# A change to a kernel

A Trainium2 kernel in Tile. Each change is traced through the code before it is run; then its result is given, and at the end why.

## The inputs

From the reference program:

~~~python
D_MODEL = 1024
BATCH = 1
SEQ = 512
DEPTH = 1
D_MIX = 2 * D_MODEL
N_GROUPS_MIX = 4
GROUP_W = D_MIX // N_GROUPS_MIX
HEAD_DIM = 64
Q_BLOCK = 128
EPS = 1e-6
NEG_INF = -1e30
TINY = 1e-30
FOX_HEADS = GROUP_W // HEAD_DIM
FOX_F_BIAS_INIT = 2.0
SSM_HEADS = GROUP_W // HEAD_DIM
SSM_STATE = 128
SSM_GROUPS = 2
SSM_CONV = 4
SSM_CHUNK = 128
SSM_CONV_DIM = GROUP_W + 2 * SSM_GROUPS * SSM_STATE
DT_MIN = 1e-3
DT_MAX = 1e-1
NSA_HEADS = GROUP_W // HEAD_DIM
NSA_KV_HEADS = 2
NSA_REP = NSA_HEADS // NSA_KV_HEADS
NSA_KV_W = NSA_KV_HEADS * HEAD_DIM
CMP_BLOCK = 32
CMP_STRIDE = 16
CMP_HIDDEN = 2 * HEAD_DIM
SEL_BLOCK = 64
SEL_TOPK = 16
WINDOW = 512
SEL_FORCE = 1e9
MEM_TOKENS = 256
MEM_HEADS = 4
MEM_HEAD_DIM = GROUP_W // MEM_HEADS
REL_BUCKETS = 32
REL_MAX_DIST = 128
FOX_COLS = 4 * GROUP_W + FOX_HEADS
SSM_COLS = GROUP_W + SSM_CONV_DIM + SSM_HEADS
NSA_COLS = 2 * GROUP_W + 6 * NSA_KV_W + 3 * NSA_HEADS
MEM_COLS = 2 * GROUP_W
_drawn_inputs = setup_inputs
def setup_inputs(seed: int = 0) -> dict:
    key = jax.random.key(seed)
    ks = jax.random.split(key, 20)
    f32 = jnp.float32
    def nrm(k, shape, scale):
        return scale * jax.random.normal(k, shape, f32)
    dt = jnp.exp(jax.random.uniform(ks[7], (DEPTH, SSM_HEADS), f32, math.log(DT_MIN), math.log(DT_MAX)))
    return {
        'x': nrm(ks[0], (BATCH, SEQ, D_MODEL), 1.0),
        'mem': nrm(ks[1], (BATCH, MEM_TOKENS, D_MODEL), 1.0),
        'norm_g': 1.0 + nrm(ks[2], (DEPTH, D_MODEL), 0.02),
        'w_in': nrm(ks[3], (DEPTH, D_MODEL, IN_COLS), D_MODEL ** -0.5),
        'fox_f_bias': FOX_F_BIAS_INIT + nrm(ks[4], (DEPTH, FOX_HEADS), 0.5),
        'ssm_conv_w': nrm(ks[5], (DEPTH, SSM_CONV, SSM_CONV_DIM), SSM_CONV ** -0.5),
        'ssm_conv_b': nrm(ks[6], (DEPTH, SSM_CONV_DIM), 0.02),
        'ssm_dt_bias': dt + jnp.log(-jnp.expm1(-dt)),
        'ssm_a_log': jnp.log(jax.random.uniform(ks[8], (DEPTH, SSM_HEADS), f32, 1.0, 16.0)),
        'ssm_d': 1.0 + nrm(ks[9], (DEPTH, SSM_HEADS), 0.1),
        'ssm_norm_g': 1.0 + nrm(ks[10], (DEPTH, GROUP_W), 0.02),
        'nsa_cmp_pe': nrm(ks[11], (DEPTH, 2, CMP_BLOCK, HEAD_DIM), 0.02),
        'nsa_cmp_w1': nrm(ks[12], (DEPTH, 2, CMP_BLOCK * HEAD_DIM, CMP_HIDDEN), (CMP_BLOCK * HEAD_DIM) ** -0.5),
        'nsa_cmp_w2': nrm(ks[13], (DEPTH, 2, CMP_HIDDEN, HEAD_DIM), CMP_HIDDEN ** -0.5),
        'rel_bias_table': nrm(ks[14], (REL_BUCKETS, NSA_HEADS), 0.5),
        'mem_norm_g': 1.0 + nrm(ks[15], (DEPTH, D_MODEL), 0.02),
        'w_mem_kv': nrm(ks[16], (DEPTH, D_MODEL, 2 * GROUP_W), D_MODEL ** -0.5),
        'w_out': nrm(ks[17], (DEPTH, D_MIX, D_MODEL), D_MIX ** -0.5),
        'final_norm_g': 1.0 + nrm(ks[18], (D_MODEL,), 0.02),
    }
def setup_inputs(seed=0):
    import zlib
    import numpy as np
    out = dict(_drawn_inputs(seed))
    spreads = {}
    factors = {'norm_g': 4.187,
     'ssm_conv_b': 30.344,
     'ssm_norm_g': 47.416,
     'nsa_cmp_pe': 37.022,
     'rel_bias_table': 3.498,
     'mem_norm_g': 8.0,
     'final_norm_g': 8.477,
     'ssm_d': 8.0}
    for name, (base, spread) in spreads.items():
        noise = np.random.default_rng([zlib.crc32(name.encode()), seed]).standard_normal(out[name].shape)
        drawn = base * np.exp(spread * noise) if base else spread * noise
        out[name] = __import__('jax').numpy.asarray(drawn.astype(out[name].dtype))
    for name, factor in factors.items():
        out[name] = (out[name] * factor).astype(out[name].dtype)
    return out
~~~

## The kernel

This version passes the check below. Parts that the changes do not touch are left out, as marked.

~~~python
import math
from contextlib import ExitStack
import numpy as np
import concourse.bass as bass
import concourse.tile as tile
from concourse import mybir
from concourse._compat import with_exitstack
FT = mybir.dt.float32
FR = mybir.dt.float32r
BF = mybir.dt.bfloat16
AF = mybir.ActivationFunctionType
OP = mybir.AluOpType
S, D, M = 512, 1024, 256
KT = D // 128
BIG = 1e30
EPS = 1e-6
BTW = 528
RVW = 656
WARM = 14
QF, QM, QN, QS = 70e3, 50e3, 130e3, 8e3
FOX, SSM, NSA, MEM = 0, 2056, 3600, 5416
ORDER = (
    [("bv", i) for i in range(4)] + [("bc", i) for i in range(3)]
    + [("fq", 0), ("fk", 0), ("fq", 1), ("fk", 1), ("fg", 0), ("fq", 2), ("fk", 2), ("fg", 1),
       ("fq", 3), ("fk", 3), ("fg", 2), ("fg", 3)]
    + [("mk", i) for i in range(4)] + [("mv", i) for i in range(4)] + [("mq", 0)]
    + [("mq", 1), ("mg", 0), ("mq", 2), ("mg", 1), ("mq", 3), ("mg", 2), ("mg", 3)]
    + [("kc", 0), ("vc", 0), ("ks", 0), ("kw", 0), ("nq", 0)]
    + [("nq", 1), ("ng", 0), ("wo0", 0), ("wo0", 1), ("wo0", 2), ("wo0", 3), ("wo3", 0), ("wo3", 1), ("nq", 2), ("ng", 1), ("wo3", 2), ("wo3", 3), ("nq", 3),
       ("ng", 2), ("ng", 3)]
    + [("xb", i) for i in range(8)]
    + [("z", i) for i in range(4)]
    + [("wo2", i) for i in range(4)]
    + [("wo1", i) for i in range(4)]
)
class Sched:
    def __init__(self, ready):
        self.ready = ready
        self.todo = []
        self.done = set()
        self.clock = 0.0
        self.vec = 0.0
        self.spent = 0.0
    def add(self, key, gen):
        self.todo.append((key, gen))
    def fill(self, force=False):
        if not self.todo or not (force or self.ready(self.todo[0][0])):
            return False
        key, gen = self.todo[0]
# ... lines 50 to 53 left out
        except StopIteration:
            self.todo.pop(0)
            self.done.add(key)
        return True
    def need(self, key):
        while key not in self.done:
            self.fill(True)
    def wait(self, lat):
        t = self.clock + lat
        while self.clock < t:
            if not self.fill():
                self.clock = t
    def ran(self, pe, vec, lat):
        self.clock += pe
        self.vec = max(self.vec, self.clock) + vec
        return self.vec + lat
    def pipeline(self, steps, stages, depth, weight, quota):
        n = len(stages)
        at = [0] * n
        due = {}
        total = sum(weight(x) for x in steps)
        base, seen = self.spent, 0.0
        while at[-1] < len(steps):
            best = None
            for k in range(n - 1, -1, -1):
                i = at[k]
                if i >= len(steps) or (k and i >= at[k - 1]) or (k == 0 and i - at[-1] >= depth):
                    continue
                t = due.get((k, i), 0.0)
                if t <= self.clock:
                    best = (t, k, i)
                    break
                if best is None or t < best[0]:
                    best = (t, k, i)
            t, k, i = best
            if t > self.clock:
                if self.fill():
                    continue
                self.clock = t
            if k == 0:
                while self.spent - base < quota * seen / total and self.fill():
                    pass
                seen += weight(steps[i])
            r = stages[k](steps[i])
            due[k + 1, i] = self.ran(*r)
            at[k] += 1
@with_exitstack
def block_kernel(ctx, tc, I, out, dbg=None):
    nc = tc.nc
    V, A, P, T = nc.vector, nc.scalar, nc.gpsimd, nc.tensor
    NG = 52
    sb = ctx.enter_context(tc.tile_pool(name="sb", bufs=1))
    ps = ctx.enter_context(tc.tile_pool(name="ps", bufs=8, space=bass.MemoryType.PSUM))
    dr = ctx.enter_context(tc.tile_pool(name="dr", bufs=1, space=bass.MemoryType.DRAM))
    ctx.enter_context(tc.manual_schedule())
    def G(name, dt=FT, w=512, p=128):
        return sb.tile([p, w], dt, name=name, tag="g", bufs=NG)
    def B4(name, shape, dt=FT):
        return sb.tile(shape, dt, name=name, tag="b4", bufs=8)
    def C1(name, shape, dt=FT):
        return sb.tile(shape, dt, name=name)
    def SM(name, w):
        return sb.tile([128, w], FT, name=name, tag="sm", bufs=20)
    def MD(name, w):
        return sb.tile([128, w], FT, name=name, tag="md", bufs=6)
    def PS(name):
        return ps.tile([128, 512], FT, name=name, tag="ps", bufs=8)
    raw, wh, wl, state = {}, {}, {}, {"load": 0, "split": 0, "next": 0}
    def load(n):
        while state["load"] < min(n, len(ORDER)):
            i = state["load"]
            raw[i] = sb.tile([128, 1024], FT, name="raw", bufs=2)
            nc.sync.dma_start(out=raw[i], in_=I["wst"][i])
            state["load"] += 1
    def split(n):
        while state["split"] < min(n, len(ORDER)):
            i = state["split"]
            load(i + 1)
            wh[i] = sb.tile([128, 1024], FR, name="wh", bufs=4)
            wl[i] = sb.tile([128, 1024], FR, name="wl", bufs=4)
            A.activation(wh[i], raw[i], AF.Copy)
            P.tensor_tensor(out=wl[i], in0=raw[i], in1=wh[i].bitcast(FT), op=OP.subtract)
            del raw[i]
            state["split"] += 1
    def get(key):
        i = state["next"]
        assert ORDER[i] == key, (ORDER[i], key)
        state["next"] += 1
        split(i + 3)
        load(i + 5)
        return wh.pop(i), wl.pop(i)
    vec = C1("vec", [128, 120])
    nc.sync.dma_start(out=vec, in_=I["vec"])
    xt = [G(f"xt{k}") for k in range(KT)]
    for k in range(KT):
        nc.sync.dma_start(out=xt[k], in_=I["xT"][:, k, :])
        if k in (0, 2):
            load(k // 2 + 1)
    xn = [B4("xn", [128, D]) for t in range(4)]
    for t in range(4):
        nc.sync.dma_start(out=xn[t], in_=I["xn"][t])
    cst = C1("cst", [128, 788])
    nc.sync.dma_start(out=cst, in_=I["cst"])
    ident, U, cmask, ind = cst[:, 0:128], cst[:, 128:256], cst[:, 256:768], cst[:, 768:776]
    m4, cgi = cst[0:64, 776:780], cst[0:64, 780:788]
    v_ng, v_mg = vec[:, 0:8], vec[:, 8:16]
    v_cw, v_cb = vec[:, 16:48], vec[:, 48:56]
    v_d, v_sg = vec[:, 56:60], vec[:, 60:64]
    v_pe = vec[:, 64:96]
    v_fd, v_al = vec[:, 96:112], vec[:, 112:120]
# ... lines 164 to 167 left out
    def rsq(src, n, scale, name):
        v = SM(name + "v", n)
        V.tensor_scalar(out=v, in0=src, scalar1=scale, scalar2=EPS, op0=OP.mult, op1=OP.add)
        r = SM(name + "r", n)
        P.tensor_tensor(out=r, in0=v, in1=nhalf[:, :n], op=OP.pow)
        return r
    def bcast_rows(p, r, n, c0=0):
        for t in range(n):
            T.matmul(p[:, t * 128:(t + 1) * 128], r[:, c0 + t:c0 + t + 1].to_broadcast([128, 128]), ident,
                     start=True, stop=True)
    def three(out_, a, b, first, last, n):
        pairs = ((a[0], b[0]), (a[0], b[1]), (a[1], b[0]))
        for i, (x, y) in enumerate(pairs):
            T.matmul(out_, x, y, start=first and i == 0, stop=last and i == 2)
    warm = G("warm", BF)
    V.memset(warm, 0.0)
    pw = PS("pw")
    for i in range(WARM):
        T.matmul(pw, warm[:, :128], warm, start=True, stop=True)
    fv = [G(f"fv{t}") for t in range(4)]
    nv = C1("nv", [128, 4, 296])
    uh, ul, hh, hl = [], [], [], []
    for k in range(KT):
        uh.append(G("uh", FR))
        A.activation(uh[k], xt[k], AF.Copy, scale=v_ng[:, k:k + 1])
        ul.append(G("ul", FR))
        V.scalar_tensor_tensor(out=ul[k], in0=xt[k], scalar=v_ng[:, k:k + 1], in1=uh[k].bitcast(FT),
                               op0=OP.mult, op1=OP.subtract)
        if k % 2:
            split(min(k // 2 + 1, 2))
    ss = SM("ss", 4)
    for t in range(4):
        A.activation(xn[t], xn[t], AF.Square, accum_out=ss[:, t:t + 1])
    rx = rsq(ss, 4, 1.0 / D, "rx")
    def proj_b(name, n, per, width):
        pb = [PS("pb") for t in range(4)]
        for i in range(n):
            h_, l_ = get((name, i))
            ks_ = range(i * per, min((i + 1) * per, KT))
            for x, w_ in (("h", h_), ("l", l_)):
                for k in ks_:
                    cs = slice((k - i * per) * width, (k - i * per + 1) * width)
                    for t in range(4):
                        tk = slice(t * 128, (t + 1) * 128)
                        if x == "h":
                            T.matmul(pb[t][:, :width], uh[k][:, tk], w_[:, cs], start=k == 0, stop=False)
                            T.matmul(pb[t][:, :width], ul[k][:, tk], w_[:, cs], start=False, stop=False)
                        else:
                            T.matmul(pb[t][:, :width], uh[k][:, tk], w_[:, cs], start=False, stop=k == KT - 1)
            if name == "bc" and i == 0:
                norm_x()
        return pb
    def norm_x():
        pr = PS("pr")
        bcast_rows(pr, rx, 4)
        for k in range(KT):
            V.scalar_tensor_tensor(out=xt[k], in0=xt[k], scalar=v_ng[:, k:k + 1], in1=pr, op0=OP.mult, op1=OP.mult)
            hh.append(G("hh", FR))
            A.activation(hh[k], xt[k], AF.Copy)
            hl.append(G("hl", FR))
            P.tensor_tensor(out=hl[k], in0=xt[k], in1=hh[k].bitcast(FT), op=OP.subtract)
    def scaled(t, out_, in_):
        if t % 2:
            A.activation(out_, in_, AF.Copy, scale=rx[:, t:t + 1])
        else:
            V.tensor_scalar(out=out_, in0=in_, scalar1=rx[:, t:t + 1], scalar2=None, op0=OP.mult)
    pb = proj_b("bv", 4, 2, 512)
    for t in range(4):
        scaled(t, fv[t], pb[t])
    mt = [G("mt") for _ in range(4)]
    for i in range(4):
        nc.sync.dma_start(out=mt[i].rearrange("p (k m) -> p k m", k=2), in_=I["memT"][:, 2 * i:2 * i + 2, :])
    mn = [B4("mn", [128, D]) for _ in range(2)]
    for t in range(2):
        nc.sync.dma_start(out=mn[t], in_=I["mn"][t])
    pb = proj_b("bc", 3, 3, 296)
    for t in range(4):
        scaled(t, nv[:, t, :], pb[t][:, :296])
    o_hl = {}
    def ready(key):
        return not key[0].startswith("wo") or (int(key[0][2]), 3) in o_hl
    bg = Sched(ready)
    R = {}
    def tile_a(key, sink, h=None, width=512):
        h_, l_ = get(key)
        p = PS("pj")
        hi, lo = h if h else (hh, hl)
        for k in range(KT):
            cs = slice(k * 128, (k + 1) * 128)
            three(p[:, :width], (h_[:, cs], l_[:, cs]), (hi[k], lo[k]), k == 0, k == KT - 1, width)
            yield 3 * 0.43 * width
        sink(p[:, :width], key)
    def s_split(scale, width=512):
        def sink(p, key):
            if width == 512:
                hi, lo = G("qh", FR), G("ql", FR)
            else:
                t = G("qh", FR)
                hi, lo = t[:, :width], t[:, width:2 * width]
            if scale == 1.0:
                A.copy(out=hi, in_=p)
                V.tensor_tensor(out=lo, in0=p, in1=hi.bitcast(FT), op=OP.subtract)
            else:
                A.activation(hi, p, AF.Copy, scale=scale)
                V.scalar_tensor_tensor(out=lo, in0=p, scalar=scale, in1=hi.bitcast(FT), op0=OP.mult, op1=OP.subtract)
            R[key] = (hi, lo)
        return sink
    def s_q(p, key):
        L = [G("L", FR) for _ in range(2)]
# ... lines 277 to 284 left out
    def split_k(p, Rs, lo, cs, scale):
        for a in range(2):
            x, y = slice(64 * a, 64 * a + 64), slice(64 - 64 * a, 128 - 64 * a)
            A.activation(Rs[a][x, cs], p[x], AF.Copy, scale=scale)
        for a in range(2):
            x, y = slice(64 * a, 64 * a + 64), slice(64 - 64 * a, 128 - 64 * a)
            V.scalar_tensor_tensor(out=lo[x, cs], in0=p[x], scalar=scale, in1=Rs[a][x, cs].bitcast(FT),
                                   op0=OP.mult, op1=OP.subtract)
            V.tensor_scalar(out=Rs[a][y, cs], in0=p[x], scalar1=scale, scalar2=None, op0=OP.mult)
    def s_k(p, key):
        Rs, lo = [G("Rk", FR) for _ in range(2)], G("Rl", FR)
        split_k(p, Rs, lo, slice(0, 512), 1.0)
        R[key] = (Rs, lo)
    def qk(p, L, Rs, lo, a, qs, cs, start=True):
        hs = slice(64 * a, 64 * a + 64)
        T.matmul(p, L[a][:, qs], Rs[a][:, cs], start=start, stop=False)
        T.matmul(p, L[a][hs, qs], lo[hs, cs], start=False, stop=True)
    def s_gate(p, key):
        g = G("sg")
        A.activation(g, p, AF.Tanh, scale=0.5)
        V.scalar_tensor_tensor(out=g, in0=g, scalar=1.0, in1=p, op0=OP.add, op1=OP.mult)
        R[key] = g
    def put_o(mixer, j, o):
        hi, lo = G("oh", FR), G("ol", FR)
        A.copy(out=hi, in_=o)
        P.tensor_tensor(out=lo, in0=o, in1=hi.bitcast(FT), op=OP.subtract)
        o_hl[mixer, j] = (hi, lo)
    acc = []
    def load_acc():
        for t in range(4):
            acc.append(sb.tile([128, D], FT, name="acc", tag="b4", bufs=8))
            nc.sync.dma_start(out=acc[t], in_=I["xn"][t])
# ... lines 317 to 330 left out
    adders = {
        "fq": lambda k: tile_a(k, s_q),
        "fk": lambda k: tile_a(k, s_k),
        "fg": lambda k: tile_a(k, s_gate),
        "nq": lambda k: tile_a(k, s_q),
        "ng": lambda k: tile_a(k, s_gate),
        "z": lambda k: tile_a(k, s_gate),
        "mq": lambda k: tile_a(k, s_split(-(128 ** -0.5))),
        "mg": lambda k: tile_a(k, s_gate),
        "wo0": lambda k: out_proj(0, k[1]),
        "wo1": lambda k: out_proj(1, k[1]),
        "wo2": lambda k: out_proj(2, k[1]),
        "wo3": lambda k: out_proj(3, k[1]),
    }
    sp = C1("sp", [128, 4, 16])
    dA = C1("dA", [128, 32])
    gat = C1("gat", [128, 4, 24])
    def smalls():
        y = SM("y", 64).rearrange("p (t c) -> p t c", t=4)
        V.tensor_tensor(out=y, in0=nv[:, :, 256:272], in1=v_fd[:, None, :].to_broadcast([128, 4, 16]), op=OP.add)
        V.tensor_scalar(out=y[:, :, 0:8], in0=y[:, :, 0:8], scalar1=-1.0, scalar2=None, op0=OP.mult)
        e = SM("e", 64).rearrange("p (t c) -> p t c", t=4)
        V.scalar_tensor_tensor(out=e, in0=y, scalar=-1.0, in1=y, op0=OP.mult, op1=OP.max)
        A.activation(e, e, AF.Exp, scale=-1.0)
        z = SM("z", 64).rearrange("p (t c) -> p t c", t=4)
        V.tensor_scalar(out=z, in0=e, scalar1=2.0, scalar2=None, op0=OP.add)
        V.reciprocal(z, z)
        V.tensor_tensor(out=z, in0=z, in1=e, op=OP.mult)
        z2 = SM("z2", 64).rearrange("p (t c) -> p t c", t=4)
        V.tensor_tensor(out=z2, in0=z, in1=z, op=OP.mult)
        V.tensor_scalar(out=e, in0=z2, scalar1=1.0 / 17, scalar2=None, op0=OP.mult)
        for n in (15, 13, 11, 9, 7, 5, 3):
            V.scalar_tensor_tensor(out=e, in0=e, scalar=1.0 / n, in1=z2, op0=OP.add, op1=OP.mult)
        V.scalar_tensor_tensor(out=e, in0=e, scalar=1.0, in1=z, op0=OP.add, op1=OP.mult)
        V.tensor_scalar(out=y, in0=y, scalar1=0.0, scalar2=None, op0=OP.max)
        V.scalar_tensor_tensor(out=sp, in0=e, scalar=2.0, in1=y, op0=OP.mult, op1=OP.add)
        for i in range(4):
            V.tensor_copy(out=s4f.rearrange("p (t c) -> p t c", t=4)[:, :, 32 * i:32 * i + 8], in_=sp[:, :, 0:8])
        ea = SM("ea", 8)
        A.activation(ea, v_al, AF.Exp)
        V.scalar_tensor_tensor(out=dA.rearrange("p (t h) -> p t h", t=4), in0=sp[:, :, 8:16], scalar=-1.0,
                               in1=ea[:, None, :].to_broadcast([128, 4, 8]), op0=OP.mult, op1=OP.mult)
        A.activation(gat, nv[:, :, 272:296], AF.Tanh, scale=0.5)
        V.tensor_scalar(out=gat, in0=gat, scalar1=1.0, scalar2=0.5, op0=OP.add, op1=OP.mult)
    s4f = G("s4")
    P.memset(s4f, 0.0)
    def fox_bias():
        s4 = s4f.rearrange("p (t c) -> p t c", t=4)
        p = PS("pd")
        for t in range(4):
            for u in range(t + 1):
                T.matmul(p[:, t * 128:(t + 1) * 128], s4[:, u, :], U if u == t else ones, start=u == 0, stop=u == t)
        cr = G("cr", FR)
        A.activation(cr, p, AF.Copy, scale=-1.0)
        for r in (slice(32, 64), slice(96, 128)):
            V.scalar_tensor_tensor(out=cr[r], in0=p[r], scalar=-1.0, in1=cr[r].bitcast(FT),
                                   op0=OP.mult, op1=OP.subtract)
        sel = B4("sel", [128, 8, 128], FR)
        V.tensor_copy(out=sel, in_=ind[:, :, None].to_broadcast([128, 8, 128]))
        return cr, sel
    def softmax_neg(p, w, mask, nm, sm_, name):
        t = G(name, FT, w) if w > 64 else SM(name, w)
        V.tensor_tensor_reduce(out=t, in0=p, in1=mask, scale=1.0, scalar=BIG / 10, op0=OP.add, op1=OP.min, accum_out=nm)
        A.activation(t, t, AF.Exp, scale=-1.0, bias=nm, accum_out=sm_)
        return t
    evac_turn = [0]
    def evac(out_, in_):
        evac_turn[0] += 1
        if evac_turn[0] % 2:
            A.copy(out=out_, in_=in_)
        else:
            V.tensor_copy(out=out_, in_=in_)
    def transposes(blocks, pts):
# ... lines 404 to 414 left out
    def fox():
        st = {}
        def s1(s):
            j, b = s
            if b == 0:
                bg.need(("fk", j))
            if b >= 2 and j < 3:
                bg.need((("fq", "fk")[b - 2], j + 1))
            L = R["fq", j]
            Rs, lo = R["fk", j]
            w = (b + 1) * 128
            qs = slice(b * 128, (b + 1) * 128)
# ... lines 427 to 436 left out
            for a in range(2):
                V.tensor_scalar(out=pr[a], in0=pr[a], scalar1=rs[:, a:a + 1], scalar2=None, op0=OP.mult)
            st[s] = pr
            return 6 * max(107, 0.42 * w), 4.0 * w + 250, 1.4 * w + 2000
        def s2(s):
            j, b = s
            pr = st[s]
            pts = []
            transposes([pr[a][:, k * 128:(k + 1) * 128] for a in range(2) for k in range(b + 1)], pts)
            st[s] = pts
            return 218 * (b + 1), 300 * (b + 1), 1500
        def s3(s):
            j, b = s
            pts = st.pop(s)
            if b == 0:
                st["o"] = PS("pO")
            o = st["o"]
            for k in range(b + 1):
                for a in range(2):
                    T.matmul(o[64 * a:64 * a + 64, b * 128:(b + 1) * 128],
                             fv[k][:, (2 * j + a) * 64:(2 * j + a + 1) * 64], pts[a * (b + 1) + k],
                             start=k == 0, stop=k == b)
            if b == 3:
                bg.need(("fg", j))
                of = G("of")
                V.scalar_tensor_tensor(out=of, in0=o, scalar=0.5, in1=R.pop(("fg", j)), op0=OP.mult, op1=OP.mult)
                put_o(0, j, of)
                del R["fq", j], R["fk", j]
            return 274 * (b + 1), 0, 0
        bg.pipeline([(j, b) for j in range(4) for b in range(4)], [s1, s2, s3], 4,
                    lambda s: s[1] + 2, QF)
    rv = dr.tile([8, RVW], FT, name="rv")
    rows = [[dr.tile([128, RVW], FT, name=f"rows{j}_{a}") for a in range(2)] for j in range(4)]
    oneh = B4("oneh", [33, RVW])
    nc.sync.dma_start(out=oneh, in_=I["onehot"])
    tb = C1("tb", [33, 8])
    nc.sync.dma_start(out=tb[0:32], in_=I["rel"])
    V.memset(tb[32:33], -BIG)
    w2 = C1("w2", [128, 2, 64])
    nc.sync.dma_start(out=w2, in_=I["w2"])
    w1 = []
    def load_w1():
        for j in range(2):
            w1.append([B4("w1", [128, 8, 128]) for _ in range(2)])
            for h in range(2):
                nc.sync.dma_start(out=w1[j][h], in_=I["w1"][j, :, h * 8:(h + 1) * 8, :])
    def rel_bias():
        sbv = G("rvs", FT, 512), G("rvt", FT, 512)
        for i in range(2):
            p = PS("prv")
            cs = slice(i * 328, (i + 1) * 328)
            T.matmul(p[:8, :328], tb, oneh[:, cs], start=True, stop=True)
            A.activation(sbv[i][:8, :328], p[:8, :328], AF.Copy, scale=-1.0)
            nc.sync.dma_start(out=rv[:, cs], in_=sbv[i][:8, :328])
        for j in range(4):
            for a in range(2):
                src = rv[4 * a + j:4 * a + j + 1, :]
                nc.sync.dma_start(out=rows[j][a], in_=bass.AP(tensor=src.tensor, offset=src.offset,
                                                              ap=[[0, 128], [1, RVW]]))
            yield 0
    def bias_tile(j):
        t = B4("bt", [128, 2, BTW])
        for a in range(2):
            src = rows[j][a]
            nc.sync.dma_start(out=t[:, a, :], in_=bass.AP(tensor=src.tensor, offset=src.offset + 127,
                                                          ap=[[RVW - 1, 128], [1, BTW]]))
        return t
    kcx = [C1("kx0", [128, 544], FR), C1("kx1", [128, 544], FR)], C1("kxl", [128, 544], FR)
    vcm = C1("vcm", [32, 128])
    def s_ks(p, key):
        split_k(p, kcx[0], kcx[1], slice(32, 544), 1.0)
    xst = {}
    def s_kv(p, key):
        t = G("kv")
        A.copy(out=t, in_=p)
        x = B4("xst", [128, 2, 512])
        V.tensor_copy(out=x[0:64, 0, :], in_=t[0:64])
        V.tensor_copy(out=x[64:128, 1, 0:511], in_=t[64:128, 1:512])
        nc.sync.dma_start(out=x[64:128, 0, 0:511], in_=t[0:64, 1:512])
        nc.sync.dma_start(out=x[0:64, 1, :], in_=t[64:128, :])
        xst[key[0]] = x
    def compress():
        bg.need(("kc", 0))
        bg.need(("vc", 0))
        for x in (kcx[0][0], kcx[0][1], kcx[1]):
            V.memset(x[:, 0:32].bitcast(FT), 0.0)
        V.memset(vcm, 0.0)
        xp, ps_ = [], []
        for j, nm in ((0, "kc"), (1, "vc")):
            x = xst.pop(nm)
            xp.append(B4("xp", [128, 16, 62]))
            for c2 in range(2):
                for g in range(2):
                    P.tensor_tensor(
                        out=xp[j][:, c2 * 8:(c2 + 1) * 8, g * 31:(g + 1) * 31],
                        in0=bass.AP(tensor=x.tensor, offset=x.offset + g * 512 + c2 * 16,
                                    ap=[x.ap[0], [2, 8], [16, 31]]),
                        in1=v_pe[:, j * 16 + c2 * 8:j * 16 + c2 * 8 + 8, None].to_broadcast([128, 8, 31]), op=OP.add)
        bg.wait(5000)
        for j in range(2):
            p = PS("pcm")
            for i in range(16):
                T.matmul(p[:, :62], w1[j][i // 8][:, i % 8, :], xp[j][:, i, :], start=i == 0, stop=i == 15)
            th = SM("th", 62)
            A.activation(th, p[:, :62], AF.Tanh, scale=0.5)
            V.scalar_tensor_tensor(out=th, in0=th, scalar=1.0, in1=p[:, :62], op0=OP.add, op1=OP.mult)
            ps_.append(th)
        bg.wait(1000)
        q = PS("pcq")
        for g in range(2):
            T.matmul(q[64 * g:64 * g + 64, :31], w2[:, 0, :], ps_[0][:, g * 31:(g + 1) * 31], start=True, stop=True)
        split_k(q[:, :31], kcx[0], kcx[1], slice(0, 31), 0.5)
        q = PS("pcq")
        for g in range(2):
            T.matmul(q[:31, g * 64:(g + 1) * 64], ps_[1][:, g * 31:(g + 1) * 31], w2[:, 1, :], start=True, stop=True)
        A.activation(vcm[0:31], q[:31, :128], AF.Copy, scale=0.5)
    def nsa():
        st, bts = {}, {}
        def s1(s):
# ... lines 556 to 567 left out
            L = R["nq", j]
# ... lines 569 to 593 left out
            pcp = SM("pcp", 32)
            V.memset(pcp, 0.0) if nc_ < 32 else None
            V.tensor_scalar(out=pcp[:, :nc_], in0=tc_, scalar1=rs[:, 0:1], scalar2=None, op0=OP.mult)
            V.tensor_scalar(out=ts, in0=ts, scalar1=rs[:, 1:2], scalar2=None, op0=OP.mult)
            V.tensor_scalar(out=tw, in0=tw, scalar1=rs[:, 2:3], scalar2=None, op0=OP.mult)
            st[s] = (pcp, ts, tw)
            return 4 * max(107, 0.42 * w) + (214 if b == 3 else 30), 4.0 * w + 700, 1.4 * w + 2500
        def s2(s):
            j, b, a = s
            pcp, ts, tw = st[s]
            pts = []
            blocks = [t[:, k * 128:(k + 1) * 128] for t in (ts, tw) for k in range(b + 1)]
# ... lines 606 to 609 left out
            evac(ct[:32], p[:32, :128])
            st[s] = (pts, ct)
            return 218 * (b + 1) + 109, 300 * (b + 1), 2000
        def s3(s):
            j, b, a = s
            if a == 0:
                return 0, 0, 0
            if b == 0:
                st["o"] = PS("pO")
            o = st["o"]
            pa = [st.pop((j, b, x)) for x in range(2)]
            os_ = [o[64 * x:64 * x + 64, b * 128:(b + 1) * 128] for x in range(2)]
            for x in range(2):
                T.matmul(os_[x], vcm[:, x * 64:(x + 1) * 64], pa[x][1][:32], start=True, stop=False)
            for br in range(2):
                for k in range(b + 1):
                    for x in range(2):
                        T.matmul(os_[x], nv[:, k, br * 128 + x * 64:br * 128 + x * 64 + 64], pa[x][0][br * (b + 1) + k],
                                 start=False, stop=br == 1 and k == b)
            if b == 3:
                bg.need(("ng", j))
                of = G("of")
                V.scalar_tensor_tensor(out=of, in0=o, scalar=0.5, in1=R.pop(("ng", j)), op0=OP.mult, op1=OP.mult)
                put_o(2, j, of)
                del R["nq", j]
            return 548 * (b + 1) + 274, 0, 0
        bg.pipeline([(j, b, a) for j in range(4) for b in range(4) for a in range(2)], [s1, s2, s3], 4,
                    lambda s: s[1] + 2, QN)
    xs = {}
    def s_conv(p, key):
        i = key[1]
        cb = sb.tile([128, 516], FT, name="cb", bufs=2)
        y = G("xs")
        V.memset(cb[:, 0:3], 0.0)
        A.copy(out=cb[:, 3:515], in_=p)
        A.activation(y, p, AF.Identity, scale=cwh[:, i * 4 + 3:i * 4 + 4], bias=cbh[:, i:i + 1])
        for k in range(3):
            V.scalar_tensor_tensor(out=y, in0=cb[:, k:k + 512], scalar=cwh[:, i * 4 + k:i * 4 + k + 1], in1=y,
                                   op0=OP.mult, op1=OP.add)
        th = G("th")
        A.activation(th, y, AF.Tanh)
        V.scalar_tensor_tensor(out=y, in0=th, scalar=1.0, in1=y, op0=OP.add, op1=OP.mult)
        xs[i] = y
    cwh = C1("cwh", [128, 32])
    V.tensor_scalar(out=cwh, in0=v_cw, scalar1=0.5, scalar2=None, op0=OP.mult)
    cbh = C1("cbh", [128, 8])
    V.tensor_scalar(out=cbh, in0=v_cb, scalar1=0.5, scalar2=None, op0=OP.mult)
    umask = C1("umask", [128, 128])
    V.tensor_scalar(out=umask, in0=U, scalar1=BIG, scalar2=-BIG, op0=OP.mult, op1=OP.add)
    def ssm_pre():
        pa = PS("pa")
        T.matmul(pa[:, 0:32], U, dA, start=True, stop=True)
        T.matmul(pa[:, 32:64], ones, dA, start=True, stop=True)
        nacs, dte, decR = (C1(n, [128, 32]) for n in ("nacs", "dte", "decR"))
        V.tensor_scalar(out=nacs, in0=pa[:, 0:32], scalar1=-1.0, scalar2=None, op0=OP.mult)
        V.tensor_tensor(out=dte, in0=pa[:, 32:64], in1=nacs, op=OP.add)
        A.activation(dte, dte, AF.Exp)
        A.activation(decR, pa[:, 32:64], AF.Exp)
        dA2 = SM("dA2", 64)
        V.tensor_copy(out=dA2[:, 0:32], in_=dA)
        V.tensor_copy(out=dA2[:, 32:64], in_=dA)
        pa = PS("pa")
        T.matmul(pa[:64, :128], dA2, U, start=True, stop=True)
        ar = sb.tile([64, 128], FR, name="ar", tag="md", bufs=6)
        A.copy(out=ar, in_=pa[:64, :128])
        V.tensor_tensor(out=ar[32:64], in0=pa[32:64, :128], in1=ar[32:64].bitcast(FT), op=OP.subtract)
        bd = G("bd", FR)
        V.tensor_tensor(out=bd[:64].rearrange("p (i l) -> p i l", i=4),
                        in0=ar.bitcast(FT)[:, None, :].to_broadcast([64, 4, 128]),
                        in1=m4[:, :, None].to_broadcast([64, 4, 128]), op=OP.mult)
        cgs = B4("cgs", [64, 8, 128], FR)
        V.tensor_copy(out=cgs, in_=cgi[:, :, None].to_broadcast([64, 8, 128]))
        return nacs, dte, decR, bd, cgs
    def ssm():
        for i in range(8):
            bg.need(("xb", i))
        def hb(t, c):
            return t[:, c * 8:(c + 1) * 8, None].to_broadcast([128, 8, 64])
        dtv = SM("dtv", 32)
        V.tensor_copy(out=dtv.rearrange("p (t h) -> p t h", t=4), in_=sp[:, :, 8:16])
        y = [G("ys") for _ in range(4)]
        prev = None
        st = {}
        def s1(c):
            ck = slice(c * 128, (c + 1) * 128)
            prs = []
            for g in range(2):
                pr = PS("pR")
# ... lines 698 to 710 left out
            for g in range(2):
                pr = prs[g]
                m = G("m")
                V.tensor_tensor(out=m.rearrange("p (h l) -> p h l", h=4), in0=pr.rearrange("p (h l) -> p h l", h=4),
                                in1=umask[:, None, :].to_broadcast([128, 4, 128]), op=OP.add)
                mt.append(m)
                if c:
# ... lines 718 to 730 left out
            for g in range(2):
                m = mt[g]
                for i in range(4):
                    h = c * 8 + g * 4 + i
                    A.activation(m[:, i * 128:(i + 1) * 128], m[:, i * 128:(i + 1) * 128], AF.Exp, bias=nacs[:, h:h + 1])
                mv = m.rearrange("p (h l) -> p h l", h=4)
                V.tensor_tensor(out=mv, in0=mv, in1=pg[:, None, g * 128:(g + 1) * 128].to_broadcast([128, 4, 128]),
                                op=OP.mult)
                if c:
                    ev = ce[g].rearrange("p (h l) -> p h l", h=4)
                    P.tensor_tensor(out=ev, in0=ev, in1=xs[6 + g][:, None, ck].to_broadcast([128, 4, 128]), op=OP.mult)
            st[c] = (xdt, mt, ce, bt, xde)
            return 1800, 3200, 2500
        def s2(c):
            nonlocal prev
            xdt, mt, ce, bt, xde = st[c]
            old = prev
            if c < 3:
                pst = PS("pst")
                for g in range(2):
                    T.matmul(pst[:, g * 256:(g + 1) * 256], bt[:, g * 128:(g + 1) * 128], xde[:, g * 256:(g + 1) * 256],
                             start=True, stop=True)
                new = G("prev")
                if c == 0:
                    V.tensor_copy(out=new, in_=pst)
                else:
                    nvw = new.rearrange("p (h d) -> p h d", h=8)
                    V.tensor_tensor(out=nvw, in0=prev.rearrange("p (h d) -> p h d", h=8), in1=hb(decR, c), op=OP.mult)
                    V.tensor_tensor(out=new, in0=new, in1=pst, op=OP.add)
                prev = new
            st[c] = (xdt, mt, ce, old)
            return 860, 0, 0
        def s3(c):
            ck = slice(c * 128, (c + 1) * 128)
            xdt, mt, ce, old = st.pop(c)
            po = PS("pY")
            for j in range(4):
                for a in range(2):
                    h = 2 * j + a
                    T.matmul(po[64 * a:64 * a + 64, j * 128:(j + 1) * 128], xdt[:, h * 64:(h + 1) * 64],
                             mt[j // 2][:, (h % 4) * 128:(h % 4 + 1) * 128], start=True, stop=c == 0)
                if c:
                    for a in range(2):
                        h = 2 * j + a
                        T.matmul(po[64 * a:64 * a + 64, j * 128:(j + 1) * 128], old[:, h * 64:(h + 1) * 64],
                                 ce[j // 2][:, (h % 4) * 128:(h % 4 + 1) * 128], start=False, stop=True)
            for j in range(4):
                V.scalar_tensor_tensor(out=y[j][:, ck], in0=xs[j][:, ck], scalar=v_d[:, j:j + 1],
                                       in1=po[:, j * 128:(j + 1) * 128], op0=OP.mult, op1=OP.add)
            return 2200, 900, 0
        bg.pipeline(list(range(4)), [s1, s2, s3], 2, lambda s: 1, QS)
        sqs = []
        for j in range(4):
            bg.need(("z", j))
            V.scalar_tensor_tensor(out=y[j], in0=y[j], scalar=0.5, in1=R.pop(("z", j)), op0=OP.mult, op1=OP.mult)
            sqs.append(G("sq"))
            A.activation(sqs[j], y[j], AF.Square)
            if j % 2:
                P.tensor_tensor(out=sqs[j], in0=sqs[j], in1=sqs[j - 1], op=OP.add)
        bg.wait(5000)
        pn = PS("pn")
        for g in range(2):
# ... lines 793 to 796 left out
        r = rsq(pn[:, 0:8], 8, 1.0 / 256, "rs")
        bg.wait(1800)
        for g in range(2):
            pr = PS("prs")
# ... lines 801 to 806 left out
    def mem_r():
        ms = SM("ms", 2)
        for t in range(2):
            A.activation(mn[t], mn[t], AF.Square, accum_out=ms[:, t:t + 1])
        return rsq(ms, 2, 1.0 / D, "rm")
    def prep_mem(r):
        pr = PS("prm")
        bcast_rows(pr, r, 2)
        for i in range(4):
            hi, lo = G("mh", FR), G("ml", FR)
            for k in range(2):
                cs = slice(k * 256, (k + 1) * 256)
                V.scalar_tensor_tensor(out=mt[i][:, cs], in0=mt[i][:, cs], scalar=v_mg[:, 2 * i + k:2 * i + k + 1],
                                       in1=pr[:, :256], op0=OP.mult, op1=OP.mult)
            A.copy(out=hi, in_=mt[i])
            P.tensor_tensor(out=lo, in0=mt[i], in1=hi.bitcast(FT), op=OP.subtract)
            for k in range(2):
                mh.append(hi[:, k * 256:(k + 1) * 256])
                ml.append(lo[:, k * 256:(k + 1) * 256])
            yield 0
    def mem_v():
        p = [PS("pmv") for _ in range(2)]
        mvt = [G("mv") for _ in range(2)]
        for i in range(4):
            h_, l_ = get(("mv", i))
            for k2 in range(2):
                k = 2 * i + k2
                cs = slice(k2 * 512, (k2 + 1) * 512)
                for t in range(2):
                    tk = slice(t * 128, (t + 1) * 128)
                    three(p[t], (mh[k][:, tk], ml[k][:, tk]), (h_[:, cs], l_[:, cs]), k == 0, k == 7, 512)
                    yield 648
        for t in range(2):
            evac(mvt[t], p[t])
        R["mv"] = mvt
    def mem():
        st = {}
        def s1(s):
            j, b2 = s
            bg.need(("mq", min(j + b2, 3)))
            qh, ql = R["mq", j]
            kh, kl = R["mk", j]
            p = PS("pS")
            for i in range(2):
                qs = slice((2 * b2 + i) * 128, (2 * b2 + i + 1) * 128)
                three(p[:, i * 256:(i + 1) * 256], (qh[:, qs], ql[:, qs]), (kh, kl), True, True, 0)
            nm, sm_, rs = SM("nm", 2), SM("sm", 2), SM("rs", 2)
            V.tensor_reduce(out=nm, in_=p.rearrange("p (i m) -> p i m", i=2), axis=mybir.AxisListType.X, op=OP.min)
            t = G("pM")
            for i in range(2):
                cs = slice(i * 256, (i + 1) * 256)
                A.activation(t[:, cs], p[:, cs], AF.Exp, scale=-1.0, bias=nm[:, i:i + 1], accum_out=sm_[:, i:i + 1])
            V.reciprocal(rs, sm_)
            for i in range(2):
                cs = slice(i * 256, (i + 1) * 256)
                V.tensor_scalar(out=t[:, cs], in0=t[:, cs], scalar1=rs[:, i:i + 1], scalar2=None, op0=OP.mult)
            st[s] = t
            return 660, 1400, 3000
        def s2(s):
            t = st[s]
            p = PS("pT")
            for k in range(2):
                for i in range(2):
                    T.transpose(p[:, (k * 2 + i) * 128:(k * 2 + i + 1) * 128],
                                t[:, i * 256 + k * 128:i * 256 + (k + 1) * 128], ident)
            pt = G("pt")
            evac(pt, p)
            st[s] = pt
            return 440, 300, 1500
        def s3(s):
            j, b2 = s
            pt = st.pop(s)
            if b2 == 0:
                st["o"] = PS("pO")
            o = st["o"]
            for k in range(2):
                T.matmul(o[:, b2 * 256:(b2 + 1) * 256], R["mv"][k][:, j * 128:(j + 1) * 128],
                         pt[:, k * 256:(k + 1) * 256], start=k == 0, stop=k == 1)
            if b2 == 1:
                bg.need(("mg", j))
                of = G("of")
                V.scalar_tensor_tensor(out=of, in0=o, scalar=0.5, in1=R.pop(("mg", j)), op0=OP.mult, op1=OP.mult)
                put_o(3, j, of)
                del R["mq", j], R["mk", j]
            return 860, 0, 0
        bg.pipeline([(j, b) for j in range(4) for b in range(2)], [s1, s2, s3], 3, lambda s: 1, QM)
    smalls()
    rm = mem_r()
    extra = {
        "kc": lambda k: tile_a(k, s_kv), "vc": lambda k: tile_a(k, s_kv),
        "ks": lambda k: tile_a(k, s_ks), "kw": lambda k: tile_a(k, s_k),
        "xb": lambda k: tile_a(k, s_conv),
        "mk": lambda k: tile_a(k, s_split(1.0, 256), (mh, ml), 256),
    }
    adders.update(extra)
    seen_mv = False
    for key in ORDER[7:]:
        if key[0] == "mv":
            if not seen_mv:
                bg.add(("mv", 0), mem_v())
                seen_mv = True
            continue
        if key == ("fg", 2):
            bg.add(("memx", 0), prep_mem(rm))
        if key == ("mk", 0):
            bg.add(("rel", 0), rel_bias())
        bg.add(key, adders[key[0]](key))
    bg.need(("fq", 0))
    cr, sel = fox_bias()
    bg.need(("fk", 0))
    fox()
    load_w1()
    mem()
    compress()
    nacs, dte, decR, bd, cgs = ssm_pre()
    nsa()
    ssm()
    while bg.todo:
        bg.fill(True)
    fg_ = B4("fgn", [128, D])
    nc.sync.dma_start(out=fg_, in_=I["fng"])
    for t in range(4):
        sq = sb.tile([128, 1024], FT, name="raw", bufs=2)
        ss = SM("ss", 1)
        A.activation(sq, acc[t], AF.Square, accum_out=ss)
        r = rsq(ss, 1, 1.0 / D, "rf")
        V.scalar_tensor_tensor(out=acc[t], in0=acc[t], scalar=r, in1=fg_, op0=OP.mult, op1=OP.mult)
        nc.sync.dma_start(out=out[t], in_=acc[t])
def _bucket(dist):
    n = max(dist, 0)
    if n < 16:
        return n
    return min(16 + int(math.log(n / 16) / math.log(8) * 16), 31)
def _layout(a):
    c = np.ascontiguousarray
# ... lines 942 to 946 left out
    def ta(m, cols):
        return m[:, cols].reshape(8, 128, 128).transpose(1, 0, 2).reshape(128, 1024)
    def r(b, j):
        return np.arange(b + 128 * j, b + 128 * (j + 1))
    bcols = np.concatenate([np.arange(NSA + 896, NSA + 1024), np.arange(NSA + 1152, NSA + 1280),
                            np.arange(FOX + 2048, FOX + 2056), np.arange(SSM + 1536, SSM + 1544),
                            np.arange(NSA + 1280, NSA + 1304)])
    bv = w[:, FOX + 1024:FOX + 1536].reshape(8, 128, 512)
    bc = np.concatenate([w[:, bcols].reshape(8, 128, 296), np.zeros((1, 128, 296), w.dtype)])
    mv = wm[:, 512:].reshape(8, 128, 512)
    rows = {0: np.arange(512), 1: np.arange(512, 1024), 2: 1024 + nperm, 3: np.arange(1536, 2048)}
    wst = np.zeros((len(ORDER), 128, 1024), w.dtype)
    for i, (k, j) in enumerate(ORDER):
        if k == "bv":
            wst[i] = bv[2 * j:2 * j + 2].transpose(1, 0, 2).reshape(128, 1024)
        elif k == "bc":
            wst[i, :, :888] = bc[3 * j:3 * j + 3].transpose(1, 0, 2).reshape(128, 888)
        elif k == "mv":
            wst[i] = mv[2 * j:2 * j + 2].transpose(1, 0, 2).reshape(128, 1024)
        elif k == "mk":
            wst[i] = ta(wm, r(0, j))
        elif k[:2] == "wo":
            m = wo[rows[int(k[2])]].reshape(4, 128, 1024)[:, :, 256 * j:256 * (j + 1)]
            wst[i] = m.transpose(1, 0, 2).reshape(128, 1024)
        else:
            cols = {"fq": lambda: r(FOX, j), "fk": lambda: r(FOX + 512, j), "fg": lambda: r(FOX + 1536, j),
                    "z": lambda: r(SSM, j), "xb": lambda: r(SSM + 512, j),
# ... lines 974 to 979 left out
    def cols(v, n):
        return np.asarray(v).reshape(n, 128).T
    def rep(v):
        return np.broadcast_to(np.asarray(v).reshape(1, -1), (128, np.asarray(v).size))
# ... lines 984 to 1014 left out
def build(nc, arrays, dbg=None):
    I = {n: nc.dram_tensor("in_" + n, v.shape, mybir.dt.from_np(v.dtype), kind="ExternalInput").ap()
         for n, v in arrays.items()}
    out = nc.dram_tensor("out_0", (4, 128, 1024), FT, kind="ExternalOutput").ap()
    with tile.TileContext(nc) as tc:
        block_kernel(tc, I, out, dbg)
def kernel(**inputs):
    import concourse.bacc as bacc
    from concourse.bass_utils import run_bass_kernel_spmd
    arrays = _layout(inputs)
    nc = bacc.Bacc("TRN2", target_bir_lowering=False, num_devices=1)
    build(nc, arrays)
    r = run_bass_kernel_spmd(nc, [{"in_" + n: v for n, v in arrays.items()}], core_ids=[0])
    return r.results[0]["out_0"].reshape(1, 512, 1024)
~~~

## The check

Each version is built for the chip and then run in the instruction-level simulator with its race detector on. The run must end, and the outputs must be finite and agree with the reference within bounds. A version can fail by a data race, a semaphore race, a deadlock, NaN or inf, wrong values, a read of memory that it has not written, or a refusal by the build. The simulator fills memory that was never written with NaN and refuses most reads of bytes that still belong to an earlier tile. Tile gives a tile its slot at its first write; tiles of one tag take their slots in the order in which the code first writes them, while other ready work may be reordered; a deadlock over slots is found when the kernel is built.

## Change 1, to the kernel above

~~~diff
--- before.py
+++ after.py
@@ -21,14 +21,14 @@
 FOX, SSM, NSA, MEM = 0, 2056, 3600, 5416
 ORDER = (
     [("bv", i) for i in range(4)] + [("bc", i) for i in range(3)]
-    + [("fq", 0), ("fk", 0), ("fq", 1), ("fk", 1), ("fg", 0), ("fq", 2), ("fk", 2), ("fg", 1),
-       ("fq", 3), ("fk", 3), ("fg", 2), ("fg", 3)]
-    + [("mk", i) for i in range(4)] + [("mv", i) for i in range(4)] + [("mq", 0)]
+    + [("fq", 0), ("fk", 0), ("fq", 1), ("mk", 0), ("fk", 1), ("fg", 0), ("mk", 1), ("fq", 2), ("fk", 2), ("fg", 1),
+       ("mk", 2), ("fq", 3), ("fk", 3), ("mk", 3), ("fg", 2), ("fg", 3)]
+    + [("mv", i) for i in range(4)] + [("mq", 0)]
     + [("mq", 1), ("mg", 0), ("mq", 2), ("mg", 1), ("mq", 3), ("mg", 2), ("mg", 3)]
     + [("kc", 0), ("vc", 0), ("ks", 0), ("kw", 0), ("nq", 0)]
-    + [("nq", 1), ("ng", 0), ("wo0", 0), ("wo0", 1), ("wo0", 2), ("wo0", 3), ("wo3", 0), ("wo3", 1), ("nq", 2), ("ng", 1), ("wo3", 2), ("wo3", 3), ("nq", 3),
-       ("ng", 2), ("ng", 3)]
-    + [("xb", i) for i in range(8)]
+    + [("nq", 1), ("ng", 0), ("wo0", 0), ("wo0", 1), ("wo0", 2), ("wo0", 3), ("wo3", 0), ("wo3", 1), ("nq", 2),
+       ("ng", 1), ("wo3", 2), ("wo3", 3), ("nq", 3), ("ng", 2)]
+    + [("xb", i) for i in range(8)] + [("ng", 3)]
     + [("z", i) for i in range(4)]
     + [("wo2", i) for i in range(4)]
     + [("wo1", i) for i in range(4)]
@@ -101,7 +101,7 @@
 def block_kernel(ctx, tc, I, out, dbg=None):
     nc = tc.nc
     V, A, P, T = nc.vector, nc.scalar, nc.gpsimd, nc.tensor
-    NG = 52
+    NG = 50
     sb = ctx.enter_context(tc.tile_pool(name="sb", bufs=1))
     ps = ctx.enter_context(tc.tile_pool(name="ps", bufs=8, space=bass.MemoryType.PSUM))
     dr = ctx.enter_context(tc.tile_pool(name="dr", bufs=1, space=bass.MemoryType.DRAM))
@@ -122,7 +122,7 @@
     def load(n):
         while state["load"] < min(n, len(ORDER)):
             i = state["load"]
-            raw[i] = sb.tile([128, 1024], FT, name="raw", bufs=2)
+            raw[i] = sb.tile([128, 1024], FT, name="raw", bufs=3)
             nc.sync.dma_start(out=raw[i], in_=I["wst"][i])
             state["load"] += 1
     def split(n):
@@ -147,8 +147,8 @@
     xt = [G(f"xt{k}") for k in range(KT)]
     for k in range(KT):
         nc.sync.dma_start(out=xt[k], in_=I["xT"][:, k, :])
-        if k in (0, 2):
-            load(k // 2 + 1)
+        if k in (0, 2, 5):
+            load({0: 1, 2: 2, 5: 3}[k])
     xn = [B4("xn", [128, D]) for t in range(4)]
     for t in range(4):
         nc.sync.dma_start(out=xn[t], in_=I["xn"][t])
@@ -184,6 +184,8 @@
     pw = PS("pw")
     for i in range(WARM):
         T.matmul(pw, warm[:, :128], warm, start=True, stop=True)
+    s4f = G("s4")
+    P.memset(s4f, 0.0)
     fv = [G(f"fv{t}") for t in range(4)]
     nv = C1("nv", [128, 4, 296])
     uh, ul, hh, hl = [], [], [], []
@@ -214,7 +216,7 @@
                             T.matmul(pb[t][:, :width], ul[k][:, tk], w_[:, cs], start=False, stop=False)
                         else:
                             T.matmul(pb[t][:, :width], uh[k][:, tk], w_[:, cs], start=False, stop=k == KT - 1)
-            if name == "bc" and i == 0:
+            if name == "bv" and i == 2:
                 norm_x()
         return pb
     def norm_x():
@@ -225,7 +227,7 @@
             hh.append(G("hh", FR))
             A.activation(hh[k], xt[k], AF.Copy)
             hl.append(G("hl", FR))
-            P.tensor_tensor(out=hl[k], in0=xt[k], in1=hh[k].bitcast(FT), op=OP.subtract)
+            (P if k % 2 else V).tensor_tensor(out=hl[k], in0=xt[k], in1=hh[k].bitcast(FT), op=OP.subtract)
     def scaled(t, out_, in_):
         if t % 2:
             A.activation(out_, in_, AF.Copy, scale=rx[:, t:t + 1])
@@ -372,8 +374,6 @@
                                in1=ea[:, None, :].to_broadcast([128, 4, 8]), op0=OP.mult, op1=OP.mult)
         A.activation(gat, nv[:, :, 272:296], AF.Tanh, scale=0.5)
         V.tensor_scalar(out=gat, in0=gat, scalar1=1.0, scalar2=0.5, op0=OP.add, op1=OP.mult)
-    s4f = G("s4")
-    P.memset(s4f, 0.0)
     def fox_bias():
         s4 = s4f.rearrange("p (t c) -> p t c", t=4)
         p = PS("pd")
@@ -456,14 +456,19 @@
                     T.matmul(o[64 * a:64 * a + 64, b * 128:(b + 1) * 128],
                              fv[k][:, (2 * j + a) * 64:(2 * j + a + 1) * 64], pts[a * (b + 1) + k],
                              start=k == 0, stop=k == b)
+            st["e", s] = o
+            return 274 * (b + 1), 0, 600
+        def s4(s):
+            j, b = s
+            o = st.pop(("e", s))
             if b == 3:
                 bg.need(("fg", j))
                 of = G("of")
                 V.scalar_tensor_tensor(out=of, in0=o, scalar=0.5, in1=R.pop(("fg", j)), op0=OP.mult, op1=OP.mult)
                 put_o(0, j, of)
                 del R["fq", j], R["fk", j]
-            return 274 * (b + 1), 0, 0
-        bg.pipeline([(j, b) for j in range(4) for b in range(4)], [s1, s2, s3], 4,
+            return 0, 0, 0
+        bg.pipeline([(j, b) for j in range(4) for b in range(4)], [s1, s2, s3, s4], 5,
                     lambda s: s[1] + 2, QF)
     rv = dr.tile([8, RVW], FT, name="rv")
     rows = [[dr.tile([128, RVW], FT, name=f"rows{j}_{a}") for a in range(2)] for j in range(4)]
@@ -626,14 +631,21 @@
                     for x in range(2):
                         T.matmul(os_[x], nv[:, k, br * 128 + x * 64:br * 128 + x * 64 + 64], pa[x][0][br * (b + 1) + k],
                                  start=False, stop=br == 1 and k == b)
+            st["e", s] = o
+            return 548 * (b + 1) + 274, 0, 600
+        def s4(s):
+            j, b, a = s
+            if a == 0:
+                return 0, 0, 0
+            o = st.pop(("e", s))
             if b == 3:
                 bg.need(("ng", j))
                 of = G("of")
                 V.scalar_tensor_tensor(out=of, in0=o, scalar=0.5, in1=R.pop(("ng", j)), op0=OP.mult, op1=OP.mult)
                 put_o(2, j, of)
                 del R["nq", j]
-            return 548 * (b + 1) + 274, 0, 0
-        bg.pipeline([(j, b, a) for j in range(4) for b in range(4) for a in range(2)], [s1, s2, s3], 4,
+            return 0, 0, 0
+        bg.pipeline([(j, b, a) for j in range(4) for b in range(4) for a in range(2)], [s1, s2, s3, s4], 5,
                     lambda s: s[1] + 2, QN)
     xs = {}
     def s_conv(p, key):
@@ -668,6 +680,7 @@
         dA2 = SM("dA2", 64)
         V.tensor_copy(out=dA2[:, 0:32], in_=dA)
         V.tensor_copy(out=dA2[:, 32:64], in_=dA)
+        bg.wait(1000)
         pa = PS("pa")
         T.matmul(pa[:64, :128], dA2, U, start=True, stop=True)
         ar = sb.tile([64, 128], FR, name="ar", tag="md", bufs=6)
@@ -681,8 +694,7 @@
         V.tensor_copy(out=cgs, in_=cgi[:, :, None].to_broadcast([64, 8, 128]))
         return nacs, dte, decR, bd, cgs
     def ssm():
-        for i in range(8):
-            bg.need(("xb", i))
+        bg.need(("z", 3))
         def hb(t, c):
             return t[:, c * 8:(c + 1) * 8, None].to_broadcast([128, 8, 64])
         dtv = SM("dtv", 32)
@@ -759,7 +771,7 @@
                     V.tensor_tensor(out=new, in0=new, in1=pst, op=OP.add)
                 prev = new
             st[c] = (xdt, mt, ce, old)
-            return 860, 0, 0
+            return 860, 1200, 1500
         def s3(c):
             ck = slice(c * 128, (c + 1) * 128)
             xdt, mt, ce, old = st.pop(c)
@@ -882,14 +894,19 @@
             for k in range(2):
                 T.matmul(o[:, b2 * 256:(b2 + 1) * 256], R["mv"][k][:, j * 128:(j + 1) * 128],
                          pt[:, k * 256:(k + 1) * 256], start=k == 0, stop=k == 1)
+            st["e", s] = o
+            return 860, 0, 600
+        def s4(s):
+            j, b2 = s
+            o = st.pop(("e", s))
             if b2 == 1:
                 bg.need(("mg", j))
                 of = G("of")
                 V.scalar_tensor_tensor(out=of, in0=o, scalar=0.5, in1=R.pop(("mg", j)), op0=OP.mult, op1=OP.mult)
                 put_o(3, j, of)
                 del R["mq", j], R["mk", j]
-            return 860, 0, 0
-        bg.pipeline([(j, b) for j in range(4) for b in range(2)], [s1, s2, s3], 3, lambda s: 1, QM)
+            return 0, 0, 0
+        bg.pipeline([(j, b) for j in range(4) for b in range(2)], [s1, s2, s3, s4], 4, lambda s: 1, QM)
     smalls()
     rm = mem_r()
     extra = {
@@ -906,9 +923,9 @@
                 bg.add(("mv", 0), mem_v())
                 seen_mv = True
             continue
+        if key == ("fq", 1):
+            bg.add(("memx", 0), prep_mem(rm))
         if key == ("fg", 2):
-            bg.add(("memx", 0), prep_mem(rm))
-        if key == ("mk", 0):
             bg.add(("rel", 0), rel_bias())
         bg.add(key, adders[key[0]](key))
     bg.need(("fq", 0))
@@ -919,6 +936,7 @@
     mem()
     compress()
     nacs, dte, decR, bd, cgs = ssm_pre()
+    bg.need(("nq", 1))
     nsa()
     ssm()
     while bg.todo:
@@ -926,7 +944,7 @@
     fg_ = B4("fgn", [128, D])
     nc.sync.dma_start(out=fg_, in_=I["fng"])
     for t in range(4):
-        sq = sb.tile([128, 1024], FT, name="raw", bufs=2)
+        sq = sb.tile([128, 1024], FT, name="raw", bufs=3)
         ss = SM("ss", 1)
         A.activation(sq, acc[t], AF.Square, accum_out=ss)
         r = rsq(ss, 1, 1.0 / D, "rf")
~~~

### Trace

1. Hunks in order.
- ORDER: `mk` tiles move in among the `fq`/`fk` tiles; `("ng", 3)` moves after the eight `xb`.
- `NG` 52 to 50, tag `g`. `raw` goes from 2 to 3 buffers, with a third early load after xt[5]; the final `sq` matches.
- `s4f` and its memset move up before `uh`.
- `norm_x` runs after block 2 of `bv` instead of block 0 of `bc`; even `hl[k]` go to Vector.
- fox, nsa and mem each gain a stage `s4` holding the gate multiply and `put_o`; depths become 5, 5, 4.
- `bg.wait(1000)` in `ssm_pre`; `bg.need(("z", 3))` at the head of `ssm`; changed ssm `s2` times.
- `prep_mem` is queued before `("fq", 1)`, `rel_bias` before `("fg", 2)`; `bg.need(("nq", 1))` precedes `nsa`.

2. SBUF space. A `g` slot is 512 × 4 = 2048 bytes, so two fewer free 4096. One more `raw` buffer, 1024 × 4, costs 4096. The net change is 0 bytes.

3. Does `get` still meet its assertion? `assert ORDER[i] == key` requires background entries in ORDER's order. The adding loop walks `ORDER[7:]`; `mv` is added once and `mem_v` calls `get` four times, and the four `mv` entries stay adjacent. `fill` serves only `todo[0]`. `prep_mem` and `rel_bias` call no `get`. The order holds, and `_layout` indexes `wst` by enumerating ORDER.

4. Raw rotation. Three loads precede the splits: raw 0, 1, 2 fill three slots. The splits in the `uh` loop release 0 and 1. At `get(0)`, `split(3)` consumes raw 2, then `load(5)` writes raw 3 and 4. In general two are outstanding after `get`; three slots cover that. `wh` keeps 4 slots: at `get(2)`, `split(5)` writes wh 4 after block 0's matmuls.

5. Does early `norm_x` read anything unready? `rx = rsq(ss, ...)` is written before `pb = proj_b("bv", ...)`. `bcast_rows` uses `ident` from `cst`, loaded earlier. `xt` is overwritten in place; its raw readers are the `uh` activation and the `ul` Vector instruction, both earlier in code, so Tile orders the write after them. `bv` and `bc` matmuls read `uh` and `ul`, not `xt`. PSUM holds four `pb` plus `pr`, five of eight. The Vector form of `hl` has SBUF inputs at partition 0 and an fp32r output, as `s_split` already writes on Vector. Ordering between engines is Tile's.

6. Tag `g` at the start. Live at the end of `norm_x`: `xt` 8, `uh` 8, `ul` 8, `hh` 8, `hl` 8, `s4` 1, so 41, with `warm` released after the warm matmuls. Then `fv` 4 and `mt` 4 arrive as `xt` is released; even without releases the sum is 49. The limit of 50 is kept.

7. `s4f` reads. `smalls` copies into it at columns 32i..32i+8; `fox_bias` reads it all. The memset remains ahead of both, so the zeros exist. Closed.

8. `mk` before `mv`. `tile_a(k, s_split(1.0, 256), (mh, ml), 256)` reads `mh[k]` only when run. `prep_mem` is queued before `("fq", 1)`, ahead of `("mk", 0)`, and `fill` finishes it first. `rm` comes from `mem_r()`, before the loop. `R["mk", j]` lasts until mem's `s4` deletes it. The early `bg.need(("fq", 0))` and `bg.need(("fk", 0))` do not depend on them.

9. `rel_bias` earlier: `oneh`, `tb` and its row 32 are written at code before any fill, since `bg.need` comes later. Its `rvs`/`rvt` are two short `g` tiles. Since `fg 2` is needed within fox, `oneh` is finished before `load_w1`, which asks for four `b4` slots. That ordering closes the `b4` question there.

10. Stage `s4`, in fox. For j=0, s3 at b=0 sets `st["o"]`; every s3 stores `st["e", s] = o`, and s4 pops the same key. If s3 of (1,0) runs before s4 of (0,3), a second `pO` exists, while the earlier object is still reached through its own key. Two `pO`, two `pmv`, one `pj` and the stage's own banks must share eight. In mem a stage takes one bank, so six. In nsa `mem_v` is finished, giving two `pO` and one `pj` before its own banks. Fox's s1 lines are left out; two banks there would make seven.
For nsa, a=0 returns in both s3 and s4 and stores no `"e"` entry; a=1 stores and pops. `pipeline` runs s4 only behind s3 through `i >= at[k - 1]`. Names resolve.

11. Do later deletions break readers? `del R["fq", j], R["fk", j]` now follows s3, later than before, and s1 of that j precedes it. `put_o` for j=3 precedes pipeline exit, since `while at[-1] < len(steps)` waits for s4. So `ready` for `wo` entries is honest, and forced `nq 2` in nsa runs `wo0` and `wo3` after fox and mem are complete.

12. Is `g` of 50 enough later? Fox near its end: `hh`/`hl` 16, `fv` 4, `cr` 1, `mh`/`ml` 8, `mk` 4, `o_hl` 6, `fq 3`/`fk 3` at least 5, gate 1: 45, before in-flight `pr` and transposed tiles. That leaves about five, which is tight. The work between `fk 0` and `mv` is 10 × 5283 + 4 × 2642 = 63.4 µs, under QF of 70 µs in either order, so the late set is essentially the former one with two fewer slots. Left-out lines of s1 and `transposes` decide the exact peak.

13. nsa's end. `hh`/`hl` 16, `xs` 8, `o_hl` 6, `kw` 3, `nq 3` 2, `bd` 1, gate 1, some `z` gates 2, and three steps of two tiles: 45. Depth 5 would allow more, but s1 is paced by quota: a b=3 step has 5/112 of 130 µs, 5.8 µs of filling, against roughly 6 µs latency, so two or three steps are in flight. `bg.need(("z", 3))` then ends the use of `hh`/`hl`, freeing 16 before ssm allocates.

14. `ssm` needs `xs` 0..7. ORDER has xb, then `ng 3`, then z, so `need(("z", 3))` forces all xb. `bg.wait(1000)` in `ssm_pre` may fill more; `dA2` and `nacs` are untouched by fills. If it reaches `wo0`, `acc` takes four `b4` slots when `w1`, `xst` and `xp` have had their last reads in `compress`.

15. Weighing. Reads, keys and orders close by quoted lines. The riskiest new demand is tag `g` at 50 under deeper pipelines; the visible counts stay at or below it, but fox's peak rests partly on left-out lines, and a miss would be a slot deadlock at build. The riskiest new access, `hh` overwriting through early `norm_x`, is closed by `xt`'s readers coming first. The forecast is a pass, with deadlock as the alternative.

Verdict before the run: it passes the check (chance of passing: 73 in 100).

### Result

The version passed the check.

## Why change 1 passed

A near version produced NaN or inf:

~~~text
NonfiniteError: rows0_0_489 has 67584 nan elements, 100%
~~~

From that version to this one:

~~~diff
--- before.py
+++ after.py
@@ -926,5 +926,5 @@
         if key == ("fq", 1):
             bg.add(("memx", 0), prep_mem(rm))
-        if key == ("mv", 0):
+        if key == ("fg", 2):
             bg.add(("rel", 0), rel_bias())
         bg.add(key, adders[key[0]](key))
~~~

The risk is where `rel_bias` is queued. It alone writes `rv` and `rows`; `bias_tile` only reads `rows[j][a]`.

In the adding loop, an `mv` key reaches `continue` before the tests below it. The near version tested `key == ("mv", 0)` after that `continue`, so the test could never hold. `rel_bias` was never added to the queue, and no line wrote `rows`.

The message fits. `bias_tile` reads a pattern of 128 by `BTW` = 528 elements, which is 67584, the count reported, all NaN. The name begins `rows0_0`, as `rows{j}_{a}` does for j = 0, a = 0. Memory never written is NaN in the simulator. The message does not name the instruction; the read in `bias_tile` is likely, since its call stands in lines left out of `nsa`.

In this version `if key == ("fg", 2):` can hold: that key is in `ORDER[7:]` and is not `mv`. `fill` serves only `todo[0]`, so `rel_bias` ends before `("fg", 2)`, which fox's `s4` needs for j = 2. The writes thus stand in the code before `nsa()`, and Tile orders the reads behind them. The kernel before the change was safe through `("mk", 0)`, also not an `mv` key.

The rule that decides comes from the code: a test placed after a `continue` never sees the keys that it skips.

On a chip. No chip run of this version is shown, and a pass in the simulator leaves that open.

The trace in hindsight. The forecast of a pass was right. Two statements are off, neither in a way that changes the forecast. Step 15 speaks of "`hh` overwriting", but `norm_x` overwrites `xt`, as step 5 says, and `hh` gets new tiles. Step 10 counts six banks in mem with two `pmv`; mem's first `bg.need` on `mq` ends `mem_v` before that, so the count there is four. Step 9 came nearest: "Since `fg 2` is needed within fox" is the fact that also gets `rows` written before `nsa`, but it was used only for `b4` slots. Step 3 saw that `mv` is added once, yet no step asked whether the new condition can be reached, or who writes `rows` before `bias_tile` reads it. The counts hold: 41 and 49 in step 6, 63.4 µs and 45 in step 12, 45 in step 13. Steps 10, 12, 13 and 14 rested partly on left-out lines of fox, nsa, `transposes` and `out_proj`. The pass settles that 50 slots of tag `g` and eight banks cause no deadlock in this build.

To carry over. When a change moves the condition that queues a producer, check that the loop can still reach it past any `continue`, and that the producer is forced to finish before the first read of what it writes.
